# A change to a kernel

A Trainium2 kernel in Tile. Each change is traced through the code before it is run; then its result is given, and at the end why.

## The inputs

From the reference program:

~~~python
D_MODEL = 1024
BATCH = 1
SEQ = 256
DEPTH = 2
GRID_W = 64
CTX_LEN = 256
N_ADA = 9
FFN_DIM = 2816
RMS_EPS = 1e-6
ROPE_THETA = 10000.0
Q_BLOCK = 128
MLA_HEADS = 8
MLA_NOPE = 64
MLA_ROPE = 32
MLA_V = 64
MLA_Q_LORA = 256
MLA_KV_LORA = 128
MLA_SCALE = (MLA_NOPE + MLA_ROPE) ** -0.5
GLA_HEADS = 4
GLA_DK = 64
GLA_DV = 128
GLA_GATE_RANK = 16
GLA_GATE_TEMP = 16.0
GLA_CHUNK = 64
GQA_HEADS = 8
GQA_KV_HEADS = 2
GQA_HEAD_DIM = 64
GQA_SCALE = GQA_HEAD_DIM ** -0.5
HY_WIDTH = 512
HY_ORDER = 2
HY_SHORT = 3
HY_BANDS = 16
HY_EMB = 2 * HY_BANDS + 1
HY_HIDDEN = 64
HY_SIN_FREQ = 1.0
HY_DECAY_TARGET = 1e-2
HY_SHORT_DECAY_PCT = 0.3
HY_LONG_DECAY_PCT = 1.5
HY_FILTER_OUT_STD = 0.01
N_BRANCH = 4
BRANCH_WIDTH = 512
P_IN = sum(IN_SIZES)
kernel_name = "hybrid_parallel_mla_gla_gqa_hyena_dit_block"
~~~

The reference program's inputs, by name, type and shape:

~~~text
x: float32 [1, 256, 1024]
c: float32 [1, 1024]
ctx: float32 [1, 256, 1024]
c_ctx: float32 [1024]
ada_w: float32 [2, 1024, 9216]
ada_b: float32 [2, 9216]
norm_g: float32 [2, 3, 1024]
ffn_w_gate: float32 [2, 2, 1024, 2816]
ffn_w_up: float32 [2, 2, 1024, 2816]
ffn_w_down: float32 [2, 2, 2816, 1024]
w_in: float32 [2, 1024, 8384]
mla_q_norm_g: float32 [2, 256]
mla_w_uq: float32 [2, 256, 768]
mla_kv_norm_g: float32 [2, 128]
mla_w_ukv: float32 [2, 128, 1024]
gla_w_gate: float32 [2, 2, 16, 256]
gla_b_gate: float32 [2, 2, 256]
gla_norm_g: float32 [2, 128]
gqa_q_norm_g: float32 [2, 64]
gqa_k_norm_g: float32 [2, 64]
hy_sconv_w: float32 [2, 3, 1536]
hy_sconv_b: float32 [2, 1536]
hy_filt_w1: float32 [2, 33, 64]
hy_filt_b1: float32 [2, 64]
hy_filt_w2: float32 [2, 64, 64]
hy_filt_b2: float32 [2, 64]
hy_filt_w3: float32 [2, 64, 2048]
hy_filt_bias: float32 [2, 2, 512]
w_branch: float32 [2, 4, 512, 1024]
w_out: float32 [2, 1024, 1024]
final_g: float32 [1024]
~~~

## The kernel

This version passes the check below. Parts that the changes do not touch are left out, as marked.

~~~python
import math
from contextlib import ExitStack
import numpy as np
import concourse.bass as bass
import concourse.tile as tile
from concourse import mybir
F32 = mybir.dt.float32
F32R = mybir.dt.float32r
I32 = mybir.dt.int32
AF = mybir.ActivationFunctionType
ALU = mybir.AluOpType
AX = mybir.AxisListType
PSUM = bass.MemoryType.PSUM
P = 128
D = 1024
KD = 8
L = 256
NT = 512
DEPTH = 2
FFN = 2816
KF = FFN // P
EPS = 1e-6
PAIRS = ((0, 2), (1, 3), (4, 5), (6, 8), (7, 9), (10, 11), (12, 14), (13, 15), (16, 17))
GROUPS = ((0, 8), (8, 16), (16, 22))
VEC = {}
_o = 0
for _n, _w in (("norm_g", DEPTH * 3 * KD), ("ada_b", DEPTH * 72), ("final_g", KD), ("q_g", DEPTH * 2),
               ("kv_g", DEPTH), ("gla_b", DEPTH * 4), ("gla_g", DEPTH), ("sw", DEPTH * 36), ("sb", DEPTH * 12),
               ("hb", DEPTH * 2)):
    VEC[_n] = (_o, _w)
    _o += _w
NVEC = _o
TAB = {}
_o = 0
for _n, _w in (("kcos", 64), ("ksin", 64), ("spec", 2)):
    TAB[_n] = (_o, _w)
    _o += _w
NTAB = _o
SIZES = (256, 128, 32, 256, 256, 512, 32, 512, 512, 128, 128, 1536, 4096)
OFF = np.concatenate([[0], np.cumsum(SIZES)])
(O_CQ, O_CKV, O_KR, O_BQ, O_BK, O_BV, O_LR, O_OG, O_GQ, O_GK, O_GV, O_DP, O_GATE, _) = [int(v) for v in OFF]
AHEAD = 200
FIRST = 100
NF = 4
SHARE_W = 1
PHASES = {"first": {"fh": 11, "fl": 9, "hp": 8, "aw": 6, "ft": 5},
          "ffn": {"fh": 16, "fl": 10, "aw": 8},
          "mix": {"y": 8, "o": 16, "p": 11, "g": 10},
          "end": {"o": 12},
          "end1": {"mp": 9, "mg": 8, "qp": 9, "qg": 7},
          "end2": {"p": 11, "y": 4, "Yh": 4, "Yl": 4, "lv": 6, "lg": 4}}
SHARE = {"first": {"x": "v"},
         "ffn": {"x": "v"},
         "mix": {k: v for v, ks in (("v", "x hv mv lv"), ("p", "hp hH mp qp lp yh"), ("g", "hg mg qg lg yl"),
                                    ("y", "Yh Yl")) for k in ks.split()},
         "end": {"x": "v", "hv": "v", "mv": "v", "hg": "v", "hp": "p", "hH": "p", "yh": "p"}}
HEAD = 5
TM = ("ck", "vr", "cq", "gq0", "gq1", "bv0", "bv1", "og0", "og1")
MLA_SCALE = 96 ** -0.5
GQA_SCALE = 64 ** -0.5
def axial(dim):
    half = dim // 4
    freqs = (np.float32(10000.0) ** (-np.arange(half, dtype=np.float32) / np.float32(half))).astype(np.float32)
    t = np.arange(L)
    cs, sn = [], []
    for pos in (t // 64, t % 64):
        ang = pos.astype(np.float32)[:, None] * freqs[None, :]
        c, s = np.cos(ang).astype(np.float32), np.sin(ang).astype(np.float32)
        cs += [c, c]
        sn += [-s, s]
    return np.concatenate(cs, 1), np.concatenate(sn, 1)
def swap_cols(dim):
    half = dim // 4
    i = np.arange(dim)
    return np.where(i % (2 * half) < half, i + half, i - half)
def tables():
    T = {}
    tab = np.zeros((P, NTAB), np.float32)
    def put(n, a):
        o, w = TAB[n]
        tab[:, o:o + w] = a.reshape(P, w)
# ... lines 82 to 84 left out
    T["mtab"] = np.concatenate([np.tile(c.T, (4, 1)), np.tile(s.T, (4, 1))], 1)
    c, s = axial(64)
    T["gtab"] = np.stack([c, s]).reshape(2, 2, P, 64).transpose(2, 0, 1, 3).reshape(P, 256)
    sc = np.ones((P, NT), np.float32)
    sc[:64, 0::64] = 0.0
    sc[64:, 63::64] = 0.0
# ... lines 91 to 99 left out
    t = np.arange(L)
    ang = 2 * np.pi * ((t[:, None] * t[None, :]) % 512) / 512
    fre, fim = np.cos(ang), -np.sin(ang)
    ifim = fim.copy()
# ... lines 104 to 107 left out
    f = np.linspace(1e-4, 15, 16, dtype=np.float32)
    fw = w[:, None] * f[None, :]
    T["feat"] = np.concatenate([tl[:, None], np.cos(fw), -np.sin(fw)], -1).T
    dl = np.abs(np.linspace(math.log(1e-2) / 1.5, math.log(1e-2) / 0.3, 512, dtype=np.float32))
    wf = np.exp(-tl[:, None] * dl[None, :]).astype(np.float32)
    T["win"] = wf.reshape(2, P, 512)
    return T
def pack(inp):
    g = {k: np.asarray(v) for k, v in inp.items()}
    A = {}
    A["xT"] = np.concatenate([g["x"][0], g["ctx"][0]], 0).T.reshape(KD, P, NT)
    A["cc"] = np.stack([g["c"][0], g["c_ctx"]], -1).reshape(KD, P, 2).transpose(1, 0, 2)
    aw = g["ada_w"].reshape(DEPTH, KD, P, 18, 512)[:, :, :, np.array(PAIRS)]
    A["ada"] = aw.transpose(0, 3, 1, 2, 4, 5).reshape(DEPTH, 9, KD, P, 1024)
    gu = np.stack([g["ffn_w_gate"], g["ffn_w_up"]], 2)
    A["gu"] = (gu.reshape(DEPTH, 2, 2, KD, P, KF, P).transpose(0, 1, 5, 2, 4, 3, 6)
# ... lines 124 to 127 left out
    def put(n, a):
        o, w = VEC[n]
        v[:, o:o + w] = a.reshape(P, w)
# ... lines 131 to 155 left out
    def tiles(o, n, m=P):
        return (wi[..., o:o + n].reshape(DEPTH, KD, P, n // m, m).transpose(0, 3, 2, 1, 4)
                .reshape(DEPTH, n // m, P, KD * m))
# ... lines 159 to 182 left out
class Net:
    def __init__(self, ctx, tc, A, out):
        self.tc, self.nc, self.A, self.out = tc, tc.nc, A, out
        pool = lambda n, b, **k: ctx.enter_context(tc.tile_pool(name=n, bufs=b, **k))
# ... lines 187 to 202 left out
    def phase(self, name, sub=None):
        self.scopes[1].close()
        if sub is None:
            self.scopes[0].close()
            self.base = dict(self.fixed)
        self.pools = self.base if sub is None else dict(self.base)
        for k, b in PHASES[sub or name].items():
            self.pools[k] = self.scopes[sub is not None].enter_context(
                self.tc.tile_pool(name=f"{sub or name}_{k}", bufs=b, reuse_waits="tile"))
        self.lane = SHARE[name]
    def psa(self, i, name="acc"):
        return self.acc[i].tile([P, 512], F32, tag=f"acc{i}", name=name)
    def pss(self, name="S"):
        return self.sps.tile([P, 512], F32, tag="S", name=name)
    def pst(self, name="T"):
        return self.tps.tile([P, 512], F32, tag="T", name=name)
    def tl(self, kind, name, n=512, dt=F32):
        kind = self.lane.get(kind, kind)
        if kind not in self.pools:
            k = ("lr", "wlg", "scan", "mask", "F", "Bm", "STl", "STc").index(name)
            return self.up.tile([P, n], dt, tag=f"ul{k}", name=name)
        return self.pools[kind].tile([P, n], dt, tag=kind, name=name)
    def pair(self, kind, name, n=512, kind2=None):
        if n <= 256:
            x = self.tl(kind, name, 512, F32R)
            return x[:, :n], x[:, 256:256 + n]
        return self.tl(kind, name, n, F32R), self.tl(kind2 or kind, name, n, F32R)
    def packed(self, kind, name, n, count):
        q = 512 // n
        x = [self.tl(kind, name) for _ in range(count // q)]
        return [x[i // q][:, i % q * n:i % q * n + n] for i in range(count)]
    def t(self, name="t", dt=F32):
        return self.tl("t", name, 512, dt)
    def ld(self, tile, src):
        self.nc.sync.dma_start(out=tile, in_=src)
        return tile
    def first(self):
        return self.tc.high_priority(offset=AHEAD)
    def mm(self, out, l, r, start, stop):
        self.nc.tensor.matmul(out, l, r, start=start, stop=stop)
    def mm3(self, out, w, x, start, stop):
        self.mm(out, w[0], x[0], start, False)
        self.mm(out, w[0], x[1], False, False)
        self.mm(out, w[1], x[0], False, stop)
    def two(self, h, l, src, eng=None):
        self.nc.scalar.copy(h, src)
        (eng or self.nc.vector).tensor_sub(l, src, h)
    def two_scaled(self, h, l, src, sc):
        self.nc.scalar.activation(h, src, AF.Identity, scale=sc)
        self.nc.vector.scalar_tensor_tensor(out=l, in0=src, scalar=sc, in1=h, op0=ALU.mult, op1=ALU.subtract)
    def raw(self, ap, n, rows=P):
        r = self.wr.tile([P, 1024], F32, tag="wr", name="wr")
        self.nc.sync.dma_start(out=r[:rows, :n], in_=ap)
        return r
    def weights(self, ap, n, rows=P, piece=512):
        with self.tc.high_priority(offset=-self.ahead):
            return self.pieces(self.raw(ap, n, rows), n, rows, min(piece, n))
    def pieces(self, r, n, rows, piece):
        parts = []
        for o in range(0, n, piece):
            m = min(piece, n - o)
            h = self.wh.tile([P, 512], F32R, tag="wh", name="wh")
            l = self.wl.tile([P, 512], F32R, tag="wl", name="wl")
            self.piece += 1
            eng = self.nc.gpsimd if self.share and self.piece % self.share == 0 else None
            self.two(h[:rows, :m], l[:rows, :m], r[:rows, o:o + m], eng)
            parts.append((h, l))
        def at(c, m):
            h, l = parts[c // piece]
            c %= piece
            return h[:rows, c:c + m], l[:rows, c:c + m]
        return at
    def tr(self, out, src):
        p = src.shape[0]
        self.nc.tensor.transpose(out, src, self.ident[:p, :p])
    def tiny(self, name, n=16, dt=F32):
        return self.sm.tile([P, 16], dt, tag=name, name=name)[:, :n]
    def rsqrt(self, out, ss, n, scale):
        nc = self.nc
        v, vh, y, a = (self.tiny(x, n) for x in ("rs_v", "rs_vh", "rs_y", "rs_a"))
        i = self.tiny("rs_i", n, I32)
        nc.vector.tensor_scalar(out=v, in0=ss, scalar1=scale, scalar2=EPS, op0=ALU.mult, op1=ALU.add)
        nc.vector.tensor_single_scalar(i, v.bitcast(I32), 1, op=ALU.arith_shift_right)
        nc.vector.tensor_scalar(out=y.bitcast(I32), in0=i, scalar1=-1.0, scalar2=float(0x5f3759df),
                                op0=ALU.mult, op1=ALU.add)
        nc.vector.tensor_scalar_mul(vh, v, -0.5)
        for it in range(3):
            nc.vector.tensor_mul(a, y, y)
            nc.vector.tensor_mul(a, a, vh)
            nc.vector.scalar_tensor_tensor(out=out if it == 2 else y, in0=a, scalar=1.5, in1=y,
                                           op0=ALU.add, op1=ALU.mult)
    def load(self):
        nc, A, c = self.nc, self.A, self.const
        def ld(name, shape, src, dt=F32):
            t = c.tile(shape, dt, name=name)
            nc.sync.dma_start(out=t, in_=src)
            return t
        cc = ld("cc", [P, KD, 2], A["cc"])
        vec = ld("vec", [P, NVEC], A["vec"])
        self.v = {n: vec[:, o:o + w] for n, (o, w) in VEC.items()}
        self.ident = ld("ident", [P, P], A["ident"])
        tab = ld("tab", [P, NTAB], A["tab"])
        self.tab = {n: tab[:, o:o + w] for n, (o, w) in TAB.items()}
        self.ones = c.tile([P, 1], F32, name="ones")
        nc.vector.memset(self.ones, 1.0)
        cs = c.tile([P, KD, 32], F32, name="cs")
        nc.vector.memset(cs, 0.0)
        th = c.tile([P, KD, 2], F32, name="th")
        nc.scalar.activation(th, cc, AF.Tanh, scale=0.5)
        nc.vector.tensor_scalar(out=th, in0=th, scalar1=1.0, scalar2=0.5, op0=ALU.add, op1=ALU.mult)
        nc.vector.tensor_mul(cs[:, :, 0:2], th, cc)
        self.cs = cs
        self.xd = [self.dram.tile([KD, P, NT], F32, name=f"xd{l}") for l in range(DEPTH)]
        self.sp = {}
        self.hs = self.dram.tile([DEPTH, 2, 5, P, 512], F32, name="hs")
    def load_x(self, src, n=NT):
        self.x = []
        for k in range(KD):
            t = self.tl("x", "x")
            self.nc.sync.dma_start(out=t[:, :n], in_=src[k][:, :n])
            self.x.append(t)
    def ada(self, l, i):
        nc = self.nc
        if l not in self.mod:
            self.mod[l] = self.const.tile([P, 72, 2], F32, name=f"mod{l}")
        ps = self.pss("ada")
        n0, n1 = PAIRS[i]
        for k in range(KD):
            src = self.A["ada"][l, i, k]
            w = self.ld(self.tl("aw", "aw", 1024), src)
            w = [w[:, :512], w[:, 512:]]
            for e in range(2):
                r = 32 * (2 * (k % 2) + e)
                self.mm(ps[r:r + 32, :], self.cs[:, k, :], w[e], k < 2, k >= KD - 2)
        ev = self.t("adaev")
        nc.scalar.copy(ev, ps)
        T = self.pst("adaT")
        for q in range(4):
            self.tr(T[:, P * q:P * q + P], ev[:, P * q:P * q + P])
        T5 = T.rearrange("p (q e n z) -> p n q z e", q=4, e=2, n=2)
        w = 4 * (n1 - n0)
        dst = self.mod[l][:, 4 * n0:4 * n0 + 2 * w, :].rearrange("p (n q) s -> p n q s", n=2)
        bias = self.v["ada_b"][:, l * 72 + 4 * n0:l * 72 + 4 * n0 + 2 * w].rearrange("p (n q) -> p n q", n=2)
        r = self.sm.tile([P, 2, 4, 2], F32, tag="adar", name="adar")
        for e in range(2):
            nc.vector.tensor_reduce(out=r[:, e], in_=T5[:, e, :, 0:2, :], axis=AX.X, op=ALU.add)
            nc.vector.tensor_add(dst[:, e, :4, :], r[:, e], bias[:, e, :4].unsqueeze(2).to_broadcast([P, 4, 2]))
    def gain(self, l, i):
        t = self.sm.tile([P, KD, 2], F32, tag="G", name="G")
        g = self.v["norm_g"][:, (l * 3 + i) * KD:(l * 3 + i + 1) * KD]
        sc = self.mod[l][:, (3 * i + 1) * KD:(3 * i + 2) * KD, :]
        self.nc.vector.scalar_tensor_tensor(out=t, in0=sc, scalar=1.0, in1=g.unsqueeze(2).to_broadcast([P, KD, 2]),
                                            op0=ALU.add, op1=ALU.mult)
        return t, self.mod[l][:, 3 * i * KD:(3 * i + 1) * KD, :]
    def gate(self, l, i, f):
        t = self.sm.tile([P, KD, 2], F32, tag="gt", name="gt")
        self.nc.vector.tensor_scalar_mul(t, self.mod[l][:, (3 * i + 2) * KD:(3 * i + 3) * KD, :], f)
        return t
    def norm(self, G, sh, n, spill=None, split=False):
        nc = self.nc
        nt = n // P
        acc = self.t("nacc")
        st = self.pst("st")
        for k in range(KD):
            if spill is not None:
                nc.sync.dma_start(out=spill[k][:, :n], in_=self.x[k][:, :n])
            if k == 0:
                nc.scalar.activation(acc[:, :n], self.x[k][:, :n], AF.Square)
                continue
            sq = self.t("sq")
            nc.scalar.activation(sq[:, :n], self.x[k][:, :n], AF.Square)
            if k < KD - 1:
                nc.gpsimd.tensor_add(acc[:, :n], acc[:, :n], sq[:, :n])
        for src, last in ((acc, False), (sq, True)):
            for t in range(nt):
                self.mm(st[:, t:t + 1], src[:, t * P:t * P + P], self.ones, not last and t == 0, last and t == nt - 1)
        rs = self.tiny("rs", nt)
        self.rsqrt(rs, st[:, :nt], nt, 1.0 / D)
        B = self.pst("B")
        for t in range(nt):
            self.tr(B[:, t * P:t * P + P], rs[:, t:t + 1].to_broadcast([P, P]))
        if sh is None:
            for k in range(KD):
                o = self.t("fo")
                nc.vector.scalar_tensor_tensor(out=o[:, :n], in0=self.x[k][:, :n], scalar=G[:, k:k + 1],
                                               in1=B[:, :n], op0=ALU.mult, op1=ALU.mult)
                nc.sync.dma_start(out=self.out[k], in_=o[:, :n])
            return None
        u = []
        for k in range(KD):
            tmp = self.t("utmp")
            a = self.up.tile([P, 512], F32R, tag=f"uh{k}", name="uh")
            b = self.up.tile([P, 512], F32R, tag=f"ul{k}", name="ul")
            for s in range(n // L):
                c = slice(s * L, s * L + L)
                h, lo = ((a, b)[s][:, :L], (a, b)[s][:, L:]) if split else (a[:, c], b[:, c])
                nc.vector.scalar_tensor_tensor(out=tmp[:, c], in0=self.x[k][:, c], scalar=G[:, k, s:s + 1],
                                               in1=B[:, c], op0=ALU.mult, op1=ALU.mult)
                nc.scalar.activation(h, tmp[:, c], AF.Identity, bias=sh[:, k, s:s + 1], scale=1.0)
                nc.vector.scalar_tensor_tensor(out=lo, in0=tmp[:, c], scalar=sh[:, k, s:s + 1],
                                               in1=h, op0=ALU.add, op1=ALU.subtract)
            u.append((a, b))
        if not split:
            return lambda k, c0, c1: (u[k][0][:, c0:c1], u[k][1][:, c0:c1])
        def at(k, c0, c1):
            x, o = u[k][c0 // L], c0 // L * L
            return x[:, c0 - o:c1 - o], x[:, L + c0 - o:L + c1 - o]
        at.step = L
        return at
    def fm(self, p, w, u, n, m=P):
        q = min(n, getattr(u, "step", n))
        for c in range(0, n, q):
            for k in range(KD):
                self.mm3(p[:m, c:c + q], w(k * m, m), u(k, c, c + q), k == 0, k == KD - 1)
    def tm(self, ap, u, toks):
        ps = [self.psa(0, "tm") for _ in toks[::2]]
        for c in range(2):
            w = self.weights(ap[c], 1024)
            for t in toks:
                for j in range(4):
                    k = 4 * c + j
                    out = ps[t // 2][:, t % 2 * 256:t % 2 * 256 + 256]
                    self.mm3(out, u(k, t * P, t * P + P), w(j * 256, 256),
                             k == 0 and t % 2 == 0, k == KD - 1 and t % 2 == 1)
            if c == 0:
                yield
        return ps
    def ffn(self, l, f, u, n, gt, filler=()):
        nc, A = self.nc, self.A
        filler = list(filler)
        for g0, g1 in GROUPS:
            hs = []
            for j in range(g0, g1):
                ps = []
                for e in range(2):
                    w = self.weights(A["gu"][l, f, j, e], 1024)
                    p = self.psa(e, "gu")
                    self.fm(p, w, u, n)
                    ps.append(p)
                t = self.t("ft")
                nc.scalar.activation(t[:, :n], ps[0][:, :n], AF.Tanh, scale=0.5)
                nc.vector.scalar_tensor_tensor(out=t[:, :n], in0=t[:, :n], scalar=1.0, in1=ps[0][:, :n],
                                               op0=ALU.add, op1=ALU.mult)
                nc.vector.tensor_mul(t[:, :n], t[:, :n], ps[1][:, :n])
                h, lo = self.pair("fh", "hh", n, "fl")
                self.two(h[:, :n], lo[:, :n], t[:, :n])
                hs.append((h, lo))
                for _ in range(2 if j < 8 else 1):
                    if filler:
                        filler.pop(0)()
            if gt.__class__ is tuple:
                gt = self.gate(*gt)
            q = g1 - g0
            for m in range(KD):
                w = self.weights(A["dn"][l, f, m, :, g0 * P:g1 * P], q * P)
                p = self.psa(m % 2, "dn")
                for j in range(q):
                    self.mm3(p[:, :n], w(j * P, P), (hs[j][0][:, :n], hs[j][1][:, :n]),
                             j == 0, j == q - 1)
                self.resid(p, m, n, gt)
    def resid(self, p, m, n, gt):
        for s in range(n // L):
            c = slice(s * L, s * L + L)
            self.nc.vector.scalar_tensor_tensor(out=self.x[m][:, c], in0=p[:, c], scalar=gt[:, m, s:s + 1],
                                                in1=self.x[m][:, c], op0=ALU.mult, op1=ALU.add)
    def spill(self, l, key, i, n=512):
        t = self.tl("m", key)
        return t, lambda: self.nc.sync.dma_start(out=self.sp[l, key][i][:, :n], in_=t[:, :n])
    def prep(self, l, u, nq):
        nc, A = self.nc, self.A
        n = nq * P
        copies = (nc.scalar.copy, nc.vector.tensor_copy)
        for key in TM + ("bq", "bk"):
            self.sp[l, key] = self.dram.tile([2, P, 512], F32, name=f"sp_{key}{l}")
        for i, key in enumerate(TM):
            toks = range(nq if key in ("cq", "gq0", "gq1", "og0", "og1") else 4)
            if key == "og0":
                for kk, m, sc in (("bk", NT, 1.0), ("bq", n, 0.125)):
                    for c in range(2):
                        p = self.psa(0, kk)
                        self.fm(p, self.weights(A["w_" + kk][l, c], 1024), u, m)
                        x, put = self.spill(l, kk, c, m)
                        nc.scalar.activation(x[:, :m], p[:, :m], AF.Copy, scale=sc)
                        put()
                        yield
            ps = yield from self.tm(A["w_tm"][l, i], u, toks)
            for b, p in enumerate(ps):
                x, put = self.spill(l, key, b)
                if key in ("og0", "og1"):
                    nc.scalar.activation(x, p, AF.Tanh, scale=0.5)
                    nc.vector.scalar_tensor_tensor(out=x, in0=x, scalar=1.0, in1=p, op0=ALU.add, op1=ALU.mult)
                else:
                    copies[b % 2](x, p)
                put()
            yield
    def softmax(self, S, nk, scale):
        nc = self.nc
        mx, nb, rs, ri = (self.tiny(x, 1) for x in ("sx_m", "sx_b", "sx_s", "sx_r"))
        nc.vector.reduce_max(out=mx, in_=S[:, :nk], axis=AX.X)
        nc.vector.tensor_scalar_mul(nb, mx, -scale)
        p = self.t("P")
        nc.scalar.activation(p[:, :nk], S[:, :nk], AF.Exp, bias=nb, scale=scale, accum_out=rs)
        nc.vector.reciprocal(ri, rs)
        nc.vector.tensor_scalar_mul(p[:, :nk], p[:, :nk], ri)
        return p
    def attend(self, kind, heads, score, v, scale, s, dst):
# ... lines 509 to 512 left out
        for j in range(2):
            pt = [self.tl(kind, "pt") for _ in range(nkt // 2)]
            for i in range(2):
                S = self.pss("S")
                score(j, 2 * s + i, S[:, :nkt * P], slice(k0 * P, NT))
                p = self.softmax(S, nkt * P, scale)
                T = self.pst("PT")
                for kt in range(nkt):
# ... lines 521 to 526 left out
        O = self.pst("O")
# ... lines 528 to 546 left out
    def mla(self, l, nq, out):
        nc, A = self.nc, self.A
# ... lines 549 to 554 left out
        qtab = self.ld(self.tl("mp", "qtab"), A["mtab"])
        ss = self.tiny("m_ss", 8)
        if nq < 4:
            nc.vector.memset(ss, 1.0)
        for t in range(4):
            j = self.t("junk")
            if t < nq:
                nc.scalar.activation(j[:, :256], cqs[t], AF.Square, scale=1.0 / 16, accum_out=ss[:, t:t + 1])
            nc.scalar.activation(j[:, 256:384], cks[t], AF.Square, scale=1.0 / 16, accum_out=ss[:, 4 + t:5 + t])
        nc.vector.tensor_scalar_mul(ss[:, 4:8], ss[:, 4:8], 2.0)
        rs = self.tiny("m_rs", 8)
        self.rsqrt(rs, ss, 8, 1.0)
        krp = self.tl("mg", "krp")
        for t in range(4):
            if t < nq:
                nc.vector.tensor_scalar_mul(cqs[t], cqs[t], rs[:, t:t + 1])
            nc.scalar.activation(cks[t], cks[t], AF.Copy, scale=rs[:, 4 + t:5 + t])
            kr, o = part("vr", t, 128, 32), krp[:, 96 * t + 64:96 * t + 96]
            nc.gpsimd.memset(krp[:, 96 * t:96 * t + 64], 0.0)
            if t < 2:
                b = self.sm.tile([P, 64], F32, tag="krb", name="krb")
# ... lines 576 to 584 left out
        for k in (2, 3, 0, 1):
            T = self.pst("aT")
            w = n if k < 2 else NT
            for t in range(w // P):
                c = slice(t * P, t * P + P)
# ... lines 590 to 599 left out
            else:
                self.two(kb[0][0][64:96], kb[0][1][64:96], T[64:96])
                for i in (1, 2):
                    for e in range(2):
                        nc.gpsimd.tensor_copy(kb[i][e][64:96], kb[0][e][64:96])
        yield
        w = self.weights(A["w_uv"][l], 512)
# ... lines 607 to 630 left out
        for hp in range(4):
# ... lines 632 to 635 left out
            for j in range(2):
# ... lines 637 to 645 left out
                r = rot[h // 4][32 * (h % 4):32 * (h % 4) + 32]
                nc.gpsimd.tensor_copy(qh[64:96, :L], r[:, :L])
                nc.gpsimd.tensor_copy(ql[64:96, :L], r[:, L:])
                qs.append((qh, ql))
            yield
            def score(j, t, S, keys):
                c = slice(t * P, t * P + P)
                self.mm3(S, (qs[j][0][:96, c], qs[j][1][:96, c]), (ks[j][0][:96, keys], ks[j][1][:96, keys]), True, True)
# ... lines 654 to 659 left out
    def gqa(self, l, nq, out):
        nc, A = self.nc, self.A
# ... lines 662 to 672 left out
        def rope(o, src, e, t, heads):
            w = heads * 64
            o3, s3 = (x.rearrange("p (h d) -> p h d", h=heads) for x in (o, src))
            if t >= 2:
                nc.vector.tensor_mul(o3, s3, gv[:, 128 * e:128 * e + 64].unsqueeze(1).to_broadcast([P, heads, 64]))
                return
            b = self.t("rpb")
            nc.vector.tensor_mul(o3, s3, gt[:, e, 0, t].unsqueeze(1).to_broadcast([P, heads, 64]))
            self.swapmul(b[:, :w], src, gt[:, e, 1, t], heads, 16)
            nc.gpsimd.tensor_add(o, o, b[:, :w])
        def normed(x, heads):
            w = heads * 64
            sq = self.t("gsq")
            nc.scalar.activation(sq[:, :w], x, AF.Square)
            ss, rs = self.tiny("g_ss", heads), self.tiny("g_rs", heads)
            nc.vector.tensor_reduce(out=ss, in_=sq[:, :w].rearrange("p (h d) -> p h d", h=heads), axis=AX.X, op=ALU.add)
            self.rsqrt(rs, ss, heads, 1.0 / 64)
            x3 = x.rearrange("p (h d) -> p h d", h=heads)
            nc.vector.tensor_mul(x3, x3, rs.unsqueeze(2).to_broadcast([P, heads, 64]))
            return x
        gval = [self.ld(self.tl("qp", "gval"), self.sp[l, "vr"][b]) for b in range(2)]
        kr = self.tl("qg", "kr")
        for b in range(2):
            k = self.ld(self.tl("qg", "gk"), self.sp[l, "ck"][b])
            x = self.t("gkn")[:, :256]
            nc.gpsimd.tensor_copy(x.rearrange("p (t d) -> p t d", t=2),
                                  k.rearrange("p (t d) -> p t d", t=2)[:, :, :P])
            normed(x, 4)
# ... lines 701 to 703 left out
        T = self.pst("kT")
# ... lines 705 to 723 left out
        for hp in range(4):
            T = self.pst("qT")
# ... lines 726 to 733 left out
            def score(j, t, S, keys):
                c = slice(t * P, t * P + P)
                self.mm(S, qs[j][:, c], ks[kv][0][:, keys], True, False)
                self.mm(S, qs[j][:, c], ks[kv][1][:, keys], False, True)
            dst = self.pair("o", "oc", n)
# ... lines 739 to 744 left out
    def gla(self, l, nq, out):
        nc, A = self.nc, self.A
# ... lines 747 to 749 left out
        T = pst("lrT")
# ... lines 751 to 763 left out
        FB = [self.tl("lp", "F"), self.tl("lp", "Bm")]
# ... lines 765 to 769 left out
        for h in range(4):
# ... lines 771 to 781 left out
            nc.scalar.activation(a, a, AF.Exp, scale=-1.0)
            nc.scalar.activation(a, a, AF.Ln, bias=1.0)
            nc.vector.tensor_scalar(out=la, in0=pre, scalar1=b, scalar2=0.0, op0=ALU.add, op1=ALU.min)
            nc.vector.tensor_sub(la, la, a)
            bc, dk = a, la
            nc.vector.tensor_tensor_scan(out=bc[:64], data0=sc[:64], data1=la[:64], initial=0.0,
                                         op0=ALU.mult, op1=ALU.add)
            nc.vector.tensor_tensor_scan(out=bc[64:, ::-1], data0=sc[64:, ::-1], data1=la[64:, ::-1], initial=0.0,
                                         op0=ALU.mult, op1=ALU.add)
            b3 = bc.rearrange("p (c t) -> p c t", t=64)
            e1 = self.t("e1")
            eL = self.tiny("eL", 8)
            for e, last in ((0, 63), (1, 0)):
                q = slice(64 * e, 64 * e + 64)
                bl = b3[q, :, last:last + 1]
                nc.vector.tensor_sub(dk[q].rearrange("p (c t) -> p c t", t=64), b3[q], bl.to_broadcast([64, 8, 64]))
                nc.scalar.activation(eL[q], b3[q, :, last], AF.Exp, scale=1.0 / 16)
            nc.scalar.activation(dk, dk, AF.Exp, scale=-1.0 / 16)
            nc.scalar.activation(e1[:, :n], bc[:, :n], AF.Exp, scale=1.0 / 16)
            ki = bc
            nc.scalar.activation(ki[:, :n], bc[:, :n], AF.Exp, scale=-1.0 / 16)
            nc.vector.tensor_mul(qd[:, :n], qd[:, :n], e1[:, :n])
            nc.vector.tensor_mul(ki[:, :n], kd[:, :n], ki[:, :n])
            nc.vector.tensor_mul(kd, kd, dk)
            yield
            for e in range(2):
                X = pss("AT")
# ... lines 809 to 815 left out
            AT = self.tl("lg", "ATs")
            nc.gpsimd.tensor_add(AT[:, :n], FB[0][:, :n], FB[1][:, :n])
            T = pst("keT")
            for t in range(4):
# ... lines 820 to 822 left out
            U = [pss("U0"), pst("U1")]
# ... lines 824 to 827 left out
            ST = [self.tl("lp", "STl"), self.tl("lp", "STc")]
            state = lambda c: ST[c // 4][:, (c % 4) * P:(c % 4) * P + P]
            for q, order in ((slice(0, 64), (4, 5, 6, 7, 0, 1, 2, 3)), (slice(64, 128), (7, 6, 5, 4, 3, 2, 1, 0))):
                if nq == 4:
                    nc.vector.memset(state(order[0])[q], 0.0)
                for i in range(7):
# ... lines 834 to 837 left out
                    else:
                        nc.vector.scalar_tensor_tensor(out=state(d)[q], in0=state(c)[q], scalar=eL[q, c:c + 1], in1=up,
                                                       op0=ALU.mult, op1=ALU.add)
            yield
            O = pst("Og")
            for t in range(nq):
                c = slice(t * P, t * P + P)
                self.mm(O[:, c], AT[:, c], v(t, h), True, False)
                for e in range(2):
                    ch = 2 * t + e
                    self.mm(O[64 * e:64 * e + 64, c], qd[:, ch * 64:ch * 64 + 64], state(ch), False, True)
            z = self.t("z")
            z3 = z[:, :n].rearrange("p (t d) -> p t d", d=P)
            nc.scalar.activation(z[:, :n], O[:, :n], AF.Square)
            ss, rs = self.tiny("l_ss", nq), self.tiny("l_rs", nq)
            nc.vector.tensor_reduce(out=ss, in_=z3, axis=AX.X, op=ALU.add)
            self.rsqrt(rs, ss, nq, 1.0 / P)
            for t in range(nq):
                c = slice(t * P, t * P + P)
                nc.vector.scalar_tensor_tensor(out=z[:, c], in0=O[:, c], scalar=rs[:, t:t + 1],
                                               in1=sg(t, h), op0=ALU.mult, op1=ALU.mult)
            T = pst("obT")
            for t in range(nq):
# ... lines 861 to 865 left out
    def dft(self, n):
        f = []
        for i in range(n):
            r = self.raw(self.A["dft"][i], 512)
            h, l = self.tl("hp", "dfth", 512, F32R), self.tl("hp", "dftl", 512, F32R)
            self.two(h, l, r[:, :512])
            f.append((h, l))
        return f
    def ft(self, name):
        return self.tl("ft", name) if self.early else self.t(name)
    def fps(self, i, name):
        return self.psa(i, name) if self.early else (self.pss, self.pst)[i](name)
    def sin(self, out, ps, b):
        nc = self.nc
        a, k = self.ft("sa"), self.ft("sk")
        A, K = a[:64, :L], k[:64, :L]
        nc.vector.tensor_scalar(out=A, in0=ps, scalar1=b, scalar2=None, op0=ALU.add)
        nc.vector.tensor_scalar(out=K, in0=A, scalar1=float(0.5 / math.pi), scalar2=12582912.0, op0=ALU.mult, op1=ALU.add)
        nc.vector.tensor_scalar(out=K, in0=K, scalar1=-12582912.0, scalar2=None, op0=ALU.add)
        for c in (6.28125, 0.0019350051879882812, 3.0199159819567e-07):
            nc.vector.scalar_tensor_tensor(out=A, in0=K, scalar=-c, in1=A, op0=ALU.mult, op1=ALU.add)
        nc.vector.tensor_scalar(out=A, in0=A, scalar1=3.1415925, scalar2=-3.1415925, op0=ALU.min, op1=ALU.max)
        nc.scalar.activation(out, A, AF.Sin)
    def filters(self):
        nc, A = self.nc, self.A
        F = self.dft(2)
# ... lines 892 to 895 left out
        for l in range(DEPTH):
# ... lines 897 to 908 left out
            for od in range(2):
# ... lines 910 to 913 left out
                for t in range(2):
# ... lines 915 to 924 left out
                    d = self.ft("hdif")
                    nc.gpsimd.tensor_sub(d, f[0], f[1])
                    nc.gpsimd.tensor_add(f[0], f[0], f[1])
                    r = []
                    for x in (f[0], d):
# ... lines 930 to 935 left out
                for m in range(2):
                    for e in range(2):
# ... lines 938 to 941 left out
                        x = self.ft("spx")
                        nc.scalar.activation(x, p, AF.Copy, scale=sp[:, m:m + 1])
                        if m == 0 and e == 1:
                            nc.gpsimd.memset(x[0:1], 0.0)
                        nc.sync.dma_start(out=self.hs[l, od, 2 * m + e], in_=x)
                        if m == 0 and e == 0:
# ... lines 948 to 956 left out
    def hyena(self, l, u, nseq, out):
        nc, A = self.nc, self.A
        n = nseq * L
        def conv(i, z):
            p = self.psa(1, "dp")
            self.fm(p, self.weights(A["w_dp"][l, i], 1024), u, n)
            w = [self.v["sw"][:, l * 36 + j * 12 + i:l * 36 + j * 12 + i + 1] for j in range(3)]
            nc.scalar.activation(z[:, :n], p[:, :n], AF.Identity, scale=w[1],
                                 bias=self.v["sb"][:, l * 12 + i:l * 12 + i + 1])
            z3, p3 = (x[:, :n].rearrange("p (s t) -> p s t", t=L) for x in (z, p))
            nc.vector.scalar_tensor_tensor(out=z3[:, :, 1:], in0=p3[:, :, :L - 1], scalar=w[0], in1=z3[:, :, 1:],
                                           op0=ALU.mult, op1=ALU.add)
            nc.vector.scalar_tensor_tensor(out=z3[:, :, :L - 1], in0=p3[:, :, 1:], scalar=w[2], in1=z3[:, :, :L - 1],
                                           op0=ALU.mult, op1=ALU.add)
        src = self.packed("hv", "hv", n, 4)
        for i in range(4):
            conv(8 + i, src[i])
            yield
        F = self.dft(3)
        for od in range(2):
            zt = []
            for t in range(2 * nseq):
                T = self.pst("zT")
                for c in range(4):
                    self.tr(T[:, c * P:c * P + P], src[c][:, t * P:t * P + P])
                h, lo = self.tl("o", "zth", 512, F32R), self.tl("o", "ztl", 512, F32R)
                self.two(h, lo, T)
                zt.append((h, lo))
            yield
            H = [self.ld(self.tl("hH", "H"), self.hs[l, od, i]) for i in range(5)]
# ... lines 987 to 995 left out
            for s in range(nseq):
                Y = []
                for m in range(2):
# ... lines 999 to 1009 left out
                    nc.vector.tensor_mul(d, pz[1], H[4] if m == 0 else H[2])
                    nc.gpsimd.tensor_sub(a, a, b)
                    nc.gpsimd.tensor_add(c, c, d)
                    for x in (a, c):
                        Y.append(self.pair("Yh", "Y", 512, "Yl"))
# ... lines 1015 to 1032 left out
        out.extend(dst)
    def merge(self, l, b, ob, u, n, first=False, last=None):
        nc, A = self.nc, self.A
        if first:
            self.y = self.packed("y", "y", n, KD)
        for mp in range(4):
            wb = self.weights(A["w_br"][l, b, mp], 1024)
            for e in range(2):
# ... lines 1041 to 1043 left out
                t = self.tl("m", "mt")
                if n == NT:
                    nc.scalar.activation(t[:, :n], pg[:, :n], AF.Tanh, scale=0.5)
                    p = self.psa(1, "br")
                else:
                    p = pg[:, n:]
                for k in range(4):
                    self.mm3(p[:, :n], wb(e * 512 + k * P, P), (ob[k][0][:, :n], ob[k][1][:, :n]), k == 0, k == 3)
                if n < NT:
                    nc.scalar.activation(t[:, :n], pg[:, :n], AF.Tanh, scale=0.5)
                y = self.y[m]
                nc.vector.scalar_tensor_tensor(out=y if first else t[:, :n], in0=t[:, :n], scalar=1.0, in1=p[:, :n],
                                               op0=ALU.add, op1=ALU.mult)
                if not first:
                    nc.vector.tensor_add(y, y, t[:, :n])
                if last is not None:
                    h, lo = self.pair("yh", "yh", n, "yl")
                    self.two(h[:, :n], lo[:, :n], y)
                    last.append((h, lo))
                yield
    def weave(self, chains, fill):
        chains = list(chains)
        more = True
        while chains or more:
            for c in list(chains):
                with self.first():
                    self.ahead = AHEAD
                    if next(c, 0) is not None:
                        chains.remove(c)
                    self.ahead = 0
            more = next(fill, 0) is None
    def mixer(self, l, u, last):
        nseq = 1 if last else 2
        self.phase("end" if last else "mix")
        nq, n = 2 * nseq, nseq * L
        oa, ob, oc, od, y = [], [], [], [], []
        if last:
            self.phase("end", "end1")
            self.share = SHARE_W
            prep = self.prep(l, u, nq)
            for _ in range(2 * HEAD):
                next(prep)
            self.weave([self.mla(l, nq, oa), self.gqa(l, nq, oc)], prep)
            self.phase("end", "end2")
            def merges():
                yield from self.merge(l, 0, oa, u, n, first=True)
                yield from self.merge(l, 2, oc, u, n)
            self.weave([self.hyena(l, u, nseq, od), self.gla(l, nq, ob)], merges())
            for _ in self.merge(l, 3, od, u, n):
                pass
            self.share = 0
        else:
            self.weave([self.hyena(l, u, nseq, od)], self.prep(l, u, nq))
            self.weave([self.mla(l, nq, oa)], self.merge(l, 3, od, u, n, first=True))
            self.weave([self.gqa(l, nq, oc)], self.merge(l, 0, oa, u, n))
            self.weave([self.gla(l, nq, ob)], self.merge(l, 2, oc, u, n))
        for _ in self.merge(l, 1, ob, u, n, last=y):
            pass
        self.load_x(self.xd[l], n)
        gt = self.gate(l, 1, 0.5)
        for m in range(KD):
            w = self.weights(self.A["w_out"][l, m], 1024)
            p = self.psa(m % 2, "wo")
            self.fm(p, w, lambda k, c0, c1: (y[k][0][:, c0:c1], y[k][1][:, c0:c1]), n)
            self.resid(p, m, n, gt)
    def run(self):
        self.load()
        self.phase("first")
        f = self.filters()
        self.early = True
        next(f)
        with self.tc.high_priority(offset=FIRST):
            self.ada(0, 0)
            self.load_x(self.A["xT"])
            self.ada(0, 1)
            u = self.norm(*self.gain(0, 0), NT)
        for _ in range(NF):
            next(f, 0)
        self.early = False
        for l in range(DEPTH):
            last = l == DEPTH - 1
            n = L if last else NT
            self.ada(l, 2)
            later = lambda l, *p: [(lambda i=i: self.ada(l, i)) for i in p]
            fill = []
            if l == 0:
                fill = [lambda: next(f, 0)] * (11 - NF)
            self.ffn(l, 0, u, NT, (l, 0, 0.25), fill + later(l, 3, 4, 6, 7))
            u = self.norm(*self.gain(l, 1), NT, self.xd[l], last)
            self.ada(l, 5)
            self.mixer(l, u, last)
            self.phase("ffn")
            u = self.norm(*self.gain(l, 2), n)
            self.ada(l, 8)
            self.ffn(l, 1, u, n, (l, 2, 0.25), [] if last else later(l + 1, 0, 1))
            if not last:
                u = self.norm(*self.gain(l + 1, 0), NT)
        self.norm(self.v["final_g"], None, L)
def emit(tc, A, out):
    with ExitStack() as ctx:
        Net(ctx, tc, A, out).run()
def kernel(**inputs):
    import concourse.bacc as bacc
    from concourse.bass_utils import run_bass_kernel_spmd
    arrays = pack(inputs)
    nc = bacc.Bacc("TRN2", target_bir_lowering=False, num_devices=1)
    A = {n: nc.dram_tensor(f"in_{n}", a.shape, mybir.dt.from_np(a.dtype), kind="ExternalInput").ap()
         for n, a in arrays.items()}
    out = nc.dram_tensor("out_y", (KD, P, L), F32, kind="ExternalOutput").ap()
    with tile.TileContext(nc, ) as tc:
        emit(tc, A, out)
    r = run_bass_kernel_spmd(nc, [{f"in_{n}": a for n, a in arrays.items()}], core_ids=[0])
    y = r.results[0]["out_y"]
    return np.ascontiguousarray(y.reshape(D, L).T)[None]
~~~

## The check

Each version is built for the chip and then run in the instruction-level simulator with its race detector on. The run must end, and the outputs must be finite and agree with the reference within bounds. A version can fail by a data race, a semaphore race, a deadlock, NaN or inf, wrong values, a read of memory that it has not written, or a refusal by the build. The simulator fills memory that was never written with NaN and refuses most reads of bytes that still belong to an earlier tile. Tile gives a tile its slot at its first write; tiles of one tag take their slots in the order in which the code first writes them, while other ready work may be reordered; a deadlock over slots is found when the kernel is built.

## Change 1, to the kernel above

~~~diff
--- before.py
+++ after.py
@@ -40,7 +40,6 @@
 OFF = np.concatenate([[0], np.cumsum(SIZES)])
 (O_CQ, O_CKV, O_KR, O_BQ, O_BK, O_BV, O_LR, O_OG, O_GQ, O_GK, O_GV, O_DP, O_GATE, _) = [int(v) for v in OFF]
 AHEAD = 200
-FIRST = 100
 NF = 4
 SHARE_W = 1
 PHASES = {"first": {"fh": 11, "fl": 9, "hp": 8, "aw": 6, "ft": 5},
@@ -279,18 +278,19 @@
         return self.sm.tile([P, 16], dt, tag=name, name=name)[:, :n]
     def rsqrt(self, out, ss, n, scale):
         nc = self.nc
-        v, vh, y, a = (self.tiny(x, n) for x in ("rs_v", "rs_vh", "rs_y", "rs_a"))
-        i = self.tiny("rs_i", n, I32)
+        v, y, a, z = (self.tiny(x, n) for x in ("rs_v", "rs_y", "rs_a", "rs_z"))
+        c = 0.703952253
         nc.vector.tensor_scalar(out=v, in0=ss, scalar1=scale, scalar2=EPS, op0=ALU.mult, op1=ALU.add)
-        nc.vector.tensor_single_scalar(i, v.bitcast(I32), 1, op=ALU.arith_shift_right)
-        nc.vector.tensor_scalar(out=y.bitcast(I32), in0=i, scalar1=-1.0, scalar2=float(0x5f3759df),
+        nc.vector.tensor_scalar(out=y.bitcast(I32), in0=v.bitcast(I32), scalar1=-0.5, scalar2=float(0x5f1ffff9),
                                 op0=ALU.mult, op1=ALU.add)
-        nc.vector.tensor_scalar_mul(vh, v, -0.5)
-        for it in range(3):
-            nc.vector.tensor_mul(a, y, y)
-            nc.vector.tensor_mul(a, a, vh)
-            nc.vector.scalar_tensor_tensor(out=out if it == 2 else y, in0=a, scalar=1.5, in1=y,
-                                           op0=ALU.add, op1=ALU.mult)
+        nc.vector.tensor_mul(a, y, y)
+        nc.vector.tensor_mul(a, a, v)
+        nc.vector.scalar_tensor_tensor(out=y, in0=a, scalar=-2.38924456, in1=y, op0=ALU.add, op1=ALU.mult)
+        nc.vector.tensor_mul(a, y, y)
+        nc.vector.tensor_scalar_mul(z, y, -0.375 * c)
+        nc.vector.scalar_tensor_tensor(out=a, in0=a, scalar=c * c, in1=v, op0=ALU.mult, op1=ALU.mult)
+        nc.vector.scalar_tensor_tensor(out=a, in0=a, scalar=-10.0 / 3.0, in1=a, op0=ALU.add, op1=ALU.mult)
+        nc.vector.scalar_tensor_tensor(out=out, in0=a, scalar=5.0, in1=z, op0=ALU.add, op1=ALU.mult)
     def load(self):
         nc, A, c = self.nc, self.A, self.const
         def ld(name, shape, src, dt=F32):
@@ -358,7 +358,7 @@
         t = self.sm.tile([P, KD, 2], F32, tag="gt", name="gt")
         self.nc.vector.tensor_scalar_mul(t, self.mod[l][:, (3 * i + 2) * KD:(3 * i + 3) * KD, :], f)
         return t
-    def norm(self, G, sh, n, spill=None, split=False):
+    def stats(self, n, spill=None):
         nc = self.nc
         nt = n // P
         acc = self.t("nacc")
@@ -381,6 +381,10 @@
         B = self.pst("B")
         for t in range(nt):
             self.tr(B[:, t * P:t * P + P], rs[:, t:t + 1].to_broadcast([P, P]))
+        return B
+    def norm(self, G, sh, n, spill=None, split=False, B=None):
+        nc = self.nc
+        B = B or self.stats(n, spill)
         if sh is None:
             for k in range(KD):
                 o = self.t("fo")
@@ -390,17 +394,20 @@
             return None
         u = []
         for k in range(KD):
-            tmp = self.t("utmp")
+            xb, y = self.t("xb"), self.t("uy")
+            nc.vector.tensor_mul(xb[:, :n], self.x[k][:, :n], B[:, :n])
             a = self.up.tile([P, 512], F32R, tag=f"uh{k}", name="uh")
             b = self.up.tile([P, 512], F32R, tag=f"ul{k}", name="ul")
             for s in range(n // L):
                 c = slice(s * L, s * L + L)
                 h, lo = ((a, b)[s][:, :L], (a, b)[s][:, L:]) if split else (a[:, c], b[:, c])
-                nc.vector.scalar_tensor_tensor(out=tmp[:, c], in0=self.x[k][:, c], scalar=G[:, k, s:s + 1],
-                                               in1=B[:, c], op0=ALU.mult, op1=ALU.mult)
-                nc.scalar.activation(h, tmp[:, c], AF.Identity, bias=sh[:, k, s:s + 1], scale=1.0)
-                nc.vector.scalar_tensor_tensor(out=lo, in0=tmp[:, c], scalar=sh[:, k, s:s + 1],
-                                               in1=h, op0=ALU.add, op1=ALU.subtract)
+                nc.scalar.activation(h, xb[:, c], AF.Identity, bias=sh[:, k, s:s + 1], scale=G[:, k, s:s + 1])
+                nc.gpsimd.tensor_scalar(out=y[:, c], in0=xb[:, c], scalar1=G[:, k, s:s + 1],
+                                        scalar2=sh[:, k, s:s + 1], op0=ALU.mult, op1=ALU.add)
+                if split:
+                    nc.vector.tensor_sub(lo, y[:, c], h)
+            if not split:
+                nc.vector.tensor_sub(b[:, :n], y[:, :n], a[:, :n])
             u.append((a, b))
         if not split:
             return lambda k, c0, c1: (u[k][0][:, c0:c1], u[k][1][:, c0:c1])
@@ -1112,11 +1119,11 @@
         f = self.filters()
         self.early = True
         next(f)
-        with self.tc.high_priority(offset=FIRST):
-            self.ada(0, 0)
-            self.load_x(self.A["xT"])
-            self.ada(0, 1)
-            u = self.norm(*self.gain(0, 0), NT)
+        self.load_x(self.A["xT"])
+        self.ada(0, 0)
+        B = self.stats(NT)
+        self.ada(0, 1)
+        u = self.norm(*self.gain(0, 0), NT, B=B)
         for _ in range(NF):
             next(f, 0)
         self.early = False
@@ -1127,6 +1134,7 @@
             later = lambda l, *p: [(lambda i=i: self.ada(l, i)) for i in p]
             fill = []
             if l == 0:
+                f = self.filters()
                 fill = [lambda: next(f, 0)] * (11 - NF)
             self.ffn(l, 0, u, NT, (l, 0, 0.25), fill + later(l, 3, 4, 6, 7))
             u = self.norm(*self.gain(l, 1), NT, self.xd[l], last)
~~~

### Trace

1. Hunks in order.
- `FIRST` is deleted.
- `rsqrt`: tiny tags `rs_vh` and `rs_i` go, `rs_z` comes, with a new seed and two new correction steps.
- `norm` is split. `stats` holds spill, squares, sums, `rs` and the PSUM tile `B` (tag T). `norm` gains `B=None`.
- The `norm` body uses two tiles `xb` and `uy` (tag t) instead of `utmp`. There is a VectorE product with `B`, a ScalarE affine into `h`, a GpSimd affine into `y`, and a VectorE subtract into `lo`.
- `run` start: the priority block goes; order becomes `load_x`, `ada(0,0)`, `stats`, `ada(0,1)`, `norm(B=B)`.
- `run` loop: `f = self.filters()` is added for l == 0.

2. `FIRST`: is another use left? Its printed use was `high_priority(offset=FIRST)`, removed in the same diff. Closed.

3. `rsqrt` seed. `y bits = -0.5 * bits(v) + 0x5f1ffff9`. For v = 1 the bits are 1065353216; half is 532676608. 0x5f1ffff9 is 1595932665, and the difference is about 1063256057, which is 0x3f5ffff9 or 0.875. The fp32 ALU rounds such integers by at most about 64 units, a relative change near 1e-5. This is harmless for a seed.

4. First correction. With v = 1, a = 0.7656 and y = (0.7656 - 2.3892) * 0.875 = -1.4207. Times -c this is 1.0001. So y carries a negative sign and lacks the factor c. Next a = y*y = 2.0183, and a*c*c*v = 1.0002, which is w. Then a = (w - 10/3)*w = -2.3334. Last, z = -0.375*c*y = 0.37504, and out = (a + 5)*z = 1.0000. This is the series y1*(15 - 10w + 3w*w)/8, whose remaining error is cubic in a 1e-3 quantity. Precision holds.

5. Hazards in `rsqrt`: `out=a, in0=a, in1=a` is elementwise at identical addresses, and reads precede the write of each element. `v`, `y`, `a` and `z` are all written before their reads. `ss` may be PSUM, but it is the only tensor input there. Tile supplies the same-engine waits that the Trainium skill (VectorE page) requires for a read after a write. Closed.

6. `stats`: does every name survive the split? `nt`, `acc`, `st`, `rs` and `B` are all inside it, and `spill` is passed as `self.stats(n, spill)`. `norm` no longer needs `nt` or `rs`. The final norm, `self.norm(self.v["final_g"], None, L)`, gets B from `stats(L, None)` and reads `B[:, :256]`, written by two transposes. Closed.

7. New `norm` operands. `tensor_mul(xb, x, B)` has one PSUM input, which VectorE allows. `gpsimd.tensor_scalar` reads `xb`, `G` and `sh`, all in SBUF, and writes `y` in SBUF, so the no-PSUM rule for GpSimd is kept. Both pointer scalars are fp32. `G` is from `sm` and `sh` from `mod` in `const`.

8. Values: h = rounded(xb*G + sh), y = xb*G + sh in fp32, lo = y - h. Any last-bit difference between ScalarE and GpSimd arithmetic lands in lo, so h + lo still equals y. For n = 512 not split, s = 0 writes columns 0..255 and s = 1 columns 256..511 of `a` and `y`; then `b[:, :512]` is complete. For n = 256 only s = 0 runs and only 256 columns are read.

9. Split with n = 512: s = 0 writes h to a[:, :256] and lo to a[:, 256:]; s = 1 does so in b. `lo` reads `y[:, c]` and `h` of the same s. `at` reads the same layout. Closed.

10. Slots of tag t: each k now opens two tiles, and both close within k. The first k needs two slots; `nacc` and `sq` coexist already in `stats`, so two exist. Closed.

11. PSUM tag T: B stays live across `ada(0,1)`, which first-writes `adaT`. Does T have a second slot? The pool sizes are in the left-out part of `__init__`, so this is not decided here. `adaT` itself depends only on `ev`, so with two slots nothing cycles.

12. Modulation before `gain(0,0)`: columns 0..7 and 8..15 are read. `ada(0,0)`, pair (0, 2), writes 0..3 and 8..11; `ada(0,1)`, pair (1, 3), writes 4..7 and 12..15. Both precede `gain`. `load_x` precedes `stats`. Closed.

13. The added `f = self.filters()`. Before it, the first generator is advanced by `next(f)` once and by `for _ in range(NF)` four times, five steps. The fill list is `[lambda: next(f, 0)] * (11 - NF)`, seven calls. In the prior code the generator thus gets 1 + 4 + 7 = 12 calls, enough for both layers.

14. The lambda looks up `f` at call time, and `ffn` is called after the rebinding, so all seven calls go to the new generator. It begins at `F = self.dft(2)` and `for l in range(DEPTH)` with l = 0. The first generator's remaining work is dropped.

15. What do seven steps reach? The exact yields are left out in `filters`, but the constant 11 sizes the sequence at twelve calls over two layers. First call: dft and the start of layer 0. A middle call, the fourth, is still in layer 0. The seventh is at the start of layer 1 or thereabouts. The last five steps, with the final spectra of layer 1, never execute. The first generator's five steps concern layer 0 only, by the same count, so they do not fill the gap; they are merely repeated.

16. Is the missing work noticed or drained later? No later line calls `next(f)`. In `ffn`, `if filler: filler.pop(0)()` runs just the supplied list.

17. Who writes `self.hs[1, od, i]`? The printed writer is `nc.sync.dma_start(out=self.hs[l, od, 2 * m + e], in_=x)` inside the l loop of `filters`, with the fifth plane in its left-out neighbours. `hs` is a DRAM tile with no initial fill. In `mixer(1, ...)`, `hyena` runs `H = [self.ld(self.tl("hH", "H"), self.hs[l, od, i]) for i in range(5)]` for od = 0 and 1. For od = 1 at least, these bytes were never written.

18. Repeated layer-0 writes to `hs` carry equal values, and Tile orders them before layer 0's `hyena` reads. The repeated `dft(2)` takes four `hp` slots of eight after the readers of the old tiles are already issued in code, so no cycle appears.

19. Weighing. The arithmetic and operand changes close. The undecided point is the T slot count. The certain one on every schedule is the restarted generator: seven of twelve steps run, and layer 1 loads filter spectra nobody wrote. The load itself is a read of unwritten DRAM; NaN would be its consequence. The forecast is a failure by reading unwritten memory.

Verdict before the run: it reads memory that it has not written, or goes out of bounds (chance of passing: 6 in 100).

### Result

The version produced NaN or inf.

~~~text
NonfiniteError: hs_114 has 65536 nan elements, 100%
~~~

## Trying a fix

Steps 14 to 17 found this: rebinding `f` drops the started generator. `hs_114` is the DRAM tile `hs`, and its 65536 elements are one plane of 128 × 512, 100% NaN because never written. The seven fill calls must continue the first generator, so the rebinding goes.

~~~diff
--- before.py
+++ after.py
@@ -1135,5 +1135,4 @@
             fill = []
             if l == 0:
-                f = self.filters()
                 fill = [lambda: next(f, 0)] * (11 - NF)
             self.ffn(l, 0, u, NT, (l, 0, 0.25), fill + later(l, 3, 4, 6, 7))
~~~

The seven fill calls resume the generator after its five opening steps, twelve in all as in the passing kernel, so both layers' planes of `hs` are stored before `hyena` loads them. No tile or slot is added. The failing version already got through the build with `B` live across `ada(0,1)`. The remaining risk is a value error in `rsqrt` or in the new affine pair, which the NaN would have hidden; the arithmetic of both holds. Chance of passing: 93 in 100.

The patched version passed the check.

The pass confirms that the unwritten planes came from the dropped generator. It also shows that the new `rsqrt`, `stats` and `norm` hold together within the check's bounds, though none of them was run alone; the patched version was not run on a chip. The patch cures the fault: the missing stores are issued again. It gives up only the restart line, and `run` shows no other restart. That both layers' planes are complete after twelve calls rests on left-out yields.

## Why change 1 failed

The deciding rule is that the bytes read from a DRAM tile need a writer before their reader. It comes from the code, which gives `hs` no initial fill, and from the simulator, which fills unwritten memory with NaN. Before the change, one generator received every call, so its position carried over from the start of `run` into the fillers.

A chip would be harmed too (not run): the spectra of the unwritten planes are never computed, so `hyena` would use whatever bytes DRAM holds.

The trace in hindsight. Steps 13 and 14 decided it: the calls split 5 and 7, and the seven lambdas, built and called after the rebinding, advance the new generator. Step 17 tied this to the `hs` load, and step 19 named NaN as its consequence.

False, without effect on the verdict: step 4, "= -2.3334": with w = 1.00016 the result is -2.3336. Step 4 also has "= 0.37504", where 0.375 * 1.00008 is 0.37503.

Step 15's position of each call and step 17's "For od = 1 at least" rested on the left-out yields of `filters`; the message does not say which plane was unwritten. Step 11 left the T slot count open. The patched version keeps those lines, builds and passes, which settles that doubt. The trace named no second fault, and the run showed none.

To carry over. When a change creates a generator again that earlier lines have already advanced, recount the `next` calls that each instance receives. Then check that the last DRAM writes the generator makes still run before the loads that read them.
